# A change to a kernel

A Trainium2 kernel in Tile. Each change is traced through the code before it is run; then its result is given, and at the end why.

## The inputs

From the reference program:

~~~python
D_MODEL = 1024
BATCH = 1
SEQ = 1024
DEPTH = 1
HEAD_DIM = 64
SSM_WIDTH = 3 * D_MODEL // 8
FFT_WIDTH = D_MODEL // 4
ATT_WIDTH = D_MODEL - SSM_WIDTH - FFT_WIDTH
SSM_GROUP = 16
SSM_GROUPS = SSM_WIDTH // SSM_GROUP
SSM_STATE = 64
FFT_HEADS = FFT_WIDTH // HEAD_DIM
N_Q_HEADS = ATT_WIDTH // HEAD_DIM
N_KV_HEADS = 2
GQA_GROUP = N_Q_HEADS // N_KV_HEADS
KV_WIDTH = N_KV_HEADS * HEAD_DIM
IN_WIDTH = SSM_WIDTH + FFT_WIDTH + ATT_WIDTH + 2 * KV_WIDTH
WINDOW = 128
BLOCK = 128
KV_SPAN = 3 * BLOCK
D_FF = ((8 * D_MODEL // 3 + 255) // 256) * 256
DT_MIN = 1e-3
DT_MAX = 1e-1
RMS_EPS = 1e-6
NEG_INF = -1e30
PLE_DIM = 256
A_Q_HEADS = 8
A_KV_HEADS = 2
A_GROUP = A_Q_HEADS // A_KV_HEADS
A_WINDOW = 128
B_HEADS = 8
B_PATTERNS = ((128, 1), (512, 4), (2048, 16))
N_HEADS_TOTAL = A_Q_HEADS + B_HEADS
A_Q = A_Q_HEADS * HEAD_DIM
A_KV = A_KV_HEADS * HEAD_DIM
B_W = B_HEADS * HEAD_DIM
D_IN = A_Q + 2 * A_KV + 3 * B_W
D_MIX = A_Q + B_W
D_FF_2 = 2816
NUM_BUCKETS = 32
def setup_inputs(seed=0):
    out = dict(first_inputs(seed))
    for name, value in second_inputs(seed + 1).items():
        if name != "x":
            out[name + "_2"] = value
    return out
def setup_inputs(seed=0):
    import zlib
    import numpy as np
    out = dict(_drawn_inputs(seed))
    spreads = {}
    factors = {'b_ada': 2.981,
     'lam_re': 64.0,
     'log_dt': 24.352,
     'conv_b': 8.0,
     'ffn1_post_g_2': 3.534,
     'sinks_2': 8.0,
     'ffn2_pre_g_2': 3.091,
     'ffn2_post_g_2': 4.49,
     'ple_pre_g_2': 23.616,
     'lam_im': 8.0,
     'b_re': 8.0,
     'b_im': 8.0,
     'c_re': 8.0,
     'c_im': 8.0,
     'ple_post_g_2': 3.883}
    for name, (base, spread) in spreads.items():
        noise = np.random.default_rng([zlib.crc32(name.encode()), seed]).standard_normal(out[name].shape)
        drawn = base * np.exp(spread * noise) if base else spread * noise
        out[name] = __import__('jax').numpy.asarray(drawn.astype(out[name].dtype))
    for name, factor in factors.items():
        out[name] = (out[name] * factor).astype(out[name].dtype)
    return out
~~~

## The kernel

This version passes the check below. Parts that the changes do not touch are left out, as marked.

~~~python
import numpy as np
import concourse.bass as bass
import concourse.tile as tile
from concourse import mybir
F32 = mybir.dt.float32
F32R = mybir.dt.float32r
I32 = mybir.dt.int32
AF = mybir.ActivationFunctionType
OP = mybir.AluOpType
PSUM = bass.MemoryType.PSUM
DRAM = bass.MemoryType.DRAM
P = 128
D = 1024
NT = 8
# ... lines 15 to 18 left out
class Core:
    def __init__(self, tc, ctx, ident, wbufs=4):
# ... lines 21 to 23 left out
        self.ps = ctx.enter_context(tc.tile_pool(name="ps", bufs=1, space=PSUM))
        self.dr = ctx.enter_context(tc.tile_pool(name="dr", bufs=1, space=DRAM))
        for name, n, bufs in (("ss", 1, 4), ("rs_a", 1, 4), ("rs_i", 1, 4), ("rs_t", 1, 4), ("st0", 48, 2), ("st1", 48, 2)):
            self.g.tile([P, n], I32 if name == "rs_i" else F32, name=name, tag=name, bufs=bufs)
        self.A = [self.g.tile([P, 2, 24], F32, name=f"A{i}") for i in range(2)]
        self.taps = self.g.tile([P, 4, 44], F32, name="taps")
# ... lines 30 to 41 left out
    def raw(self, shape):
        t = self.g.tile([P, D], F32, name="raw", tag="raw", bufs=3)
        n = int(np.prod(shape[1:]))
        v = t[:, :n]
        if len(shape) == 3:
            v = v.rearrange("p (a b) -> p a b", a=shape[1])
        return v
    def split(self, hi, lo, src, eng=None):
        self.nc.scalar.activation(hi, src, AF.Copy)
        (eng or self.nc.vector).tensor_tensor(lo, src, f(hi), op=OP.subtract)
    def load_up(self, w, c0, eng=None):
        nc = self.nc
        r = self.raw([P, 8, P])
        nc.sync.dma_start(r, w[:, c0:c0 + P].rearrange("(k p) n -> p k n", p=P))
        hi = self.g.tile([P, 8, P], F32R, name="wh", tag="wh", bufs=self.wbufs)
        lo = self.g.tile([P, 8, P], F32R, name="wl", tag="wl", bufs=self.wbufs)
        self.split(hi, lo, r, eng)
        return hi, lo
    def wide(self, pool=None, n=0):
        if pool is None:
            return tuple(self.g.tile([P, D], F32R, name=t, tag=t, bufs=self.wbufs) for t in ("wh", "wl"))
        return tuple(pool.tile([P, D], F32R, name=f"{t}{n}") for t in ("wideh", "widel"))
    def load_row(self, pool, ap, mul=1.0):
        t = self.rows.pop(0) if self.rows else pool.tile([P, D], F32, name="row", tag="row", bufs=self.nrows)
        self.nc.sync.dma_start(t, ap.partition_broadcast(P))
        if mul is not None:
            self.nc.vector.tensor_scalar(t, t, mul * RS, None, op0=OP.mult)
        return t
    def hT_tiles(self):
        return [(self.g.tile([P, 8, 512], F32R, name="hh", tag="hh", bufs=2),
                 self.g.tile([P, 8, 512], F32R, name="hl", tag="hl", bufs=2)) for _ in range(2)]
    def mm(self):
        return self.ps.tile([P, 512], F32, name="mm", tag="mm", bufs=6)
    def mm3(self, out, a, b, start=True, stop=True):
        mm = self.nc.tensor.matmul
        mm(out, a[0], b[0], start=start, stop=False)
        mm(out, a[0], b[1], start=False, stop=False)
        mm(out, a[1], b[0], start=False, stop=stop)
    def up(self, out, w, hT, quarter=None):
        c = slice(0, 512) if quarter is None else slice(256 * (quarter % 2), 256 * (quarter % 2) + 256)
        for k in range(8):
            self.mm3(out[:, c], (w[0][:, k], w[1][:, k]), (hT[0][:, k, c], hT[1][:, k, c]), k == 0, k == 7)
    def quarters(self, ws, hT, h):
        ps = [self.mm() for _ in ws]
        for q in (2 * h, 2 * h + 1):
            while self.pend and self.pend[0][0] < 2 * q + 2:
                self.flush(0, 1)
            for p, w in zip(ps, ws):
# ... lines 90 to 92 left out
    def rstd(self, ss):
# ... lines 94 to 99 left out
        t = self.g.tile([P, 1], F32, name="rs_t", tag="rs_t", bufs=4)
        for c in (3.0, 12.0, 768.0):
            v.scalar_tensor_tensor(t, y, s, y, op0=OP.mult, op1=OP.mult)
            v.scalar_tensor_tensor(y, t, c, y, op0=OP.subtract, op1=OP.mult)
        return y
    def tmp(self, pool):
        return pool.tile([P, D], F32, name="tmp", tag=self.tmptag, bufs=self.tmps)
    def places(self, pool, tag, n):
        self.tmptag, self.tmps = tag, n
    def count(self):
        self.counted += 1
        return self.counted
    def meansq(self, x, junk):
        ss = self.g.tile([P, 1], F32, name="ss", tag="ss", bufs=4)
        self.nc.scalar.activation(junk, x, AF.Square, scale=1.0 / 32.0, accum_out=ss)
        return ss
    def scaled(self, y, row):
        ss = self.meansq(y, self.junk)
        self.nc.gpsimd.tensor_tensor(y, y, row, op=OP.mult)
        return self.rstd(ss)
    def norm(self, h, x, row, shift=None):
        ss = self.meansq(x, self.junk)
        if shift is None:
            self.nc.vector.scalar_tensor_tensor(h, x, self.rstd(ss), row, op0=OP.mult, op1=OP.mult)
        else:
            self.nc.gpsimd.tensor_tensor(h, x, row, op=OP.mult)
            self.nc.vector.scalar_tensor_tensor(h, h, self.rstd(ss), shift, op0=OP.mult, op1=OP.add)
    def close(self):
        if self.tail is not None:
            self.tail()
        self.tail = None
    def later(self, i, f):
        self.pend.append((i, f))
    def flush(self, keep=0, most=99):
        while len(self.pend) > keep and most > 0:
            self.pend.pop(0)[1]()
            most -= 1
    def transpose_in(self, h, hT, i):
        nc = self.nc
        hi, lo = hT[i // 4]
        c = slice((i % 4) * P, (i % 4) * P + P)
        for q in range(2):
            tp = self.ps.tile([P, 4, P], F32, name="tp", tag="tp", bufs=2)
            for k in range(4):
                nc.tensor.transpose(tp[:, k], h[:, (4 * q + k) * P:(4 * q + k + 1) * P], self.ident)
# ... lines 145 to 153 stand in the diff
            return fp.tile([P] + shape, dt, name="S", tag="S", bufs=3)
        sums = [big([2, 4, 512], F32R) for _ in range(3)]
        state = {}
        def conv_half(U, p, m, h, edge):
            c0 = h * 512
            w = [taps[:, a, m:m + 1] for a in range(4)]
            nc.scalar.activation(U[:, c0:c0 + 512], p, AF.Identity, bias=w[3], scale=w[1])
            v.scalar_tensor_tensor(U[:, c0 + 1:c0 + 512], p[:, :511], w[0], U[:, c0 + 1:c0 + 512], op0=OP.mult, op1=OP.add)
            v.scalar_tensor_tensor(U[:, c0:c0 + 511], p[:, 1:], w[2], U[:, c0:c0 + 511], op0=OP.mult, op1=OP.add)
            if h == 0:
                v.tensor_copy(edge, p[:, 511:512])
            else:
                v.scalar_tensor_tensor(U[:, 512:513], edge, w[0], U[:, 512:513], op0=OP.mult, op1=OP.add)
                v.scalar_tensor_tensor(U[:, 511:512], p[:, 0:1], w[2], U[:, 511:512], op0=OP.mult, op1=OP.add)
        def piece(j, part, h, p):
            st = state.setdefault(j, {"left": 4})
            st["left"] -= 1
            c = slice(h * 512, h * 512 + 512)
            if taps is not None:
                if part not in st:
                    st[part] = b4()
                    st[part, "e"] = fp.tile([P, 1], F32, name="edge", tag="edge", bufs=4)
                conv_half(st[part], p, j + part * nff, h, st[part, "e"])
                if not st["left"]:
                    s = st[0]
                    nc.scalar.activation(s, s, AF.Gelu_apprx_tanh)
                    v.tensor_tensor(s, s, st[1], op=OP.mult)
            else:
                if "s" not in st:
                    st["s"] = b4()
                s = st["s"]
                if part == 0:
                    nc.scalar.activation(s[:, c], p, AF.Silu)
                else:
                    v.tensor_tensor(s[:, c], s[:, c], p, op=OP.mult)
            if not st["left"]:
                nc.sync.dma_start(hidden[j], s)
        jobs = ((0, 0), (0, 1), (1, 0), (1, 1))
        ws = [k.load_up(w_gu, (j + part * nff) * P) for j, part in jobs]
        for h in range(2):
            for x, ps in zip(jobs, k.quarters(ws, hT, h)):
                piece(*x, h, ps)
        (h0, l0), (h1, l1) = hT
        up, dn = slice(0, 4), slice(4, 8)
        A11, A12, A22, S4 = (h0[:, up], l0[:, up]), (h0[:, dn], l0[:, dn]), (h1[:, dn], l1[:, dn]), (h1[:, up], l1[:, up])
        S1, S2, S3 = [(t[:, 0], t[:, 1]) for t in sums]
        for a in range(0, 4, 2):
            c = slice(a, a + 2)
            x21, x22, x11, x12 = xs = [b4().rearrange("p (a b) -> p a b", a=2) for _ in range(4)]
            for x, (hi, lo) in zip(xs, (S4, A22, A11, A12)):
                pool.tensor_tensor(x, f(hi[:, c]), f(lo[:, c]), op=OP.add)
            v.tensor_tensor(x22, x21, x22, op=OP.add)
            v.tensor_tensor(x21, x11, x21, op=OP.subtract)
            v.tensor_tensor(x11, x22, x11, op=OP.subtract)
            v.tensor_tensor(x12, x12, x11, op=OP.subtract)
            for x, (hi, lo) in ((x22, S1), (x11, S2), (x21, S3), (x12, S4)):
                k.split(hi[:, c], lo[:, c], x)
        def weights(j):
            rg, rv = k.raw([P, 8, P]), k.raw([P, 8, P])
            nc.sync.dma_start(rg, w_gu[:, j * P:j * P + P].rearrange("(k p) n -> p k n", p=P))
            nc.sync.dma_start(rv, w_gu[:, (j + nff) * P:(j + nff) * P + P].rearrange("(k p) n -> p k n", p=P))
            T = b4().rearrange("p (k n) -> p k n", k=8)
            pool.tensor_tensor(T[:, up], rv[:, up], rg[:, up], op=OP.subtract)
            W1 = [w.rearrange("p (k n) -> p k n", k=8) for w in k.wide()]
            k.split(*W1, rg)
            pool.tensor_tensor(T[:, dn], rv[:, dn], T[:, up], op=OP.subtract)
            pool.tensor_tensor(rv[:, up], rv[:, dn], rv[:, up], op=OP.subtract)
            W2 = [w.rearrange("p (k n) -> p k n", k=8) for w in k.wide()]
            k.split(*W2, T)
            W3 = [w.rearrange("p (k n) -> p k n", k=8) for w in k.wide()]
            k.split(*W3, rv)
            pool.tensor_tensor(T[:, up], rg[:, dn], T[:, dn], op=OP.subtract)
            t4 = b4(F32R).rearrange("p (a k n) -> p a k n", a=2, k=4)
            k.split(t4[:, 0], t4[:, 1], T[:, up])
            both = lambda W, c: (W[0][:, c], W[1][:, c])
            return dict(B11=both(W1, up), B21=both(W1, dn), T1=both(W2, up), T2=both(W2, dn), T3=both(W3, up),
                        B22=both(W3, dn), T4=(t4[:, 0], t4[:, 1]))
        def prod(ps, w, x, start):
            for a in range(4):
                for n, (y, z) in enumerate(((0, 0), (0, 1), (1, 0))):
                    nc.tensor.matmul(ps, w[y][:, a], x[z][:, a], start=start and a == 0 and n == 0, stop=a == 3 and n == 2,
                                     skip_group_check=True)
        lo, hi = slice(0, 512), slice(512, 1024)
        def finish_tile(j, A, w, s, V):
            prod(A, w["T4"], A22, False)
            if taps is None:
                nc.scalar.activation(s[:, hi], A, AF.Silu)
                v.tensor_tensor(s[:, hi], s[:, hi], V[:, hi], op=OP.mult)
            else:
                nc.scalar.activation(s[:, hi], A, AF.Copy)
                us = []
                for m, z in ((j, s), (j + nff, V)):
                    u = b4()
                    t = [taps[:, a, m:m + 1] for a in range(4)]
                    nc.scalar.activation(u, z, AF.Identity, bias=t[3], scale=t[1])
                    v.scalar_tensor_tensor(u[:, 1:], z[:, :D - 1], t[0], u[:, 1:], op0=OP.mult, op1=OP.add)
                    v.scalar_tensor_tensor(u[:, :D - 1], z[:, 1:], t[2], u[:, :D - 1], op0=OP.mult, op1=OP.add)
                    us.append(u)
                s = us[0]
# ... lines 253 to 258 stand in the diff
            A, B, C = k.mm(), None, None
            X = b4()
            prod(A, w["B11"], A11, True)
            nc.scalar.activation(X[:, lo], A, AF.Copy)
            if prev is not None:
                finish_tile(*prev)
            s, V = b4(), b4()
            B = k.mm()
            prod(B, w["B21"], A12, True)
            v.tensor_tensor(s[:, lo], B, X[:, lo], op=OP.add)
            if taps is None:
                nc.scalar.activation(s[:, lo], s[:, lo], AF.Silu)
            C = k.mm()
            prod(C, w["T1"], S1, True)
# ... lines 273 to 278 stand in the diff
                v.tensor_tensor(s[:, lo], s[:, lo], V[:, lo], op=OP.mult)
            prod(A, w["T3"], S3, False)
            v.tensor_tensor(V[:, hi], A, X[:, hi], op=OP.add)
            prev = (j, A, w, s, V)
        finish_tile(*prev)
        ys = [big([4, D], F32) for _ in range(2)]
        yacc = [ys[i // 4][:, i % 4] for i in range(NT)]
        def load(j):
            r = k.raw([P, D])
            nc.sync.dma_start(r, hidden[j])
            h = b4(F32R), b4(F32R)
            k.split(*h, r)
            r = k.raw([P, D])
            nc.sync.dma_start(r, w_down[j * P:(j + 1) * P, :])
            w = k.wide()
            k.split(*w, r)
            return h + w
        def down(ready, first, last):
            for i in range(NT):
                t = slice(i * P, i * P + P)
                for n in range(2):
                    c = slice(n * 512, n * 512 + 512)
                    po = k.mm()
                    for a, (hh, hl, wh, wl) in enumerate(ready):
                        k.mm3(po, (hh[:, t], hl[:, t]), (wh[:, c], wl[:, c]), a == 0, a == len(ready) - 1)
                    if first:
                        nc.scalar.activation(yacc[i][:, c], po, AF.Copy)
                    else:
                        v.tensor_tensor(yacc[i][:, c], yacc[i][:, c], po, op=OP.add)
                if last:
# ... lines 309 to 322 stand in the diff
        k.rows = []
def strip(k, pool, dram, width, n, bufs):
    t = pool.tile([P, n], F32, name=f"strip{n}", tag=f"strip{n}", bufs=bufs)
    k.nc.sync.dma_start(t, bass.AP(tensor=dram.tensor, offset=dram.offset + P - 1, ap=[[width - 1, P], [1, n]]))
    return t
class Filler:
    def __init__(self):
        self.jobs = []
        self.unit = -1
    def add(self, gen):
        self.jobs.append(gen)
        return gen
    def step(self):
        try:
            return next(self.jobs[0])
        except StopIteration:
            self.jobs.pop(0)
            return 0.0
    def fill(self, us, last):
        while us > 0 and last in self.jobs:
            us -= self.step()
    def finish(self, gen=None):
        while self.jobs and (gen is None or gen in self.jobs):
            self.step()
class Heads:
    def __init__(self, k, pool):
        self.k, self.pool, self.rest = k, pool, None
    def split_k(self, ps, h, KS, b=None):
        nc = self.k.nc
        c = slice(h * 512, h * 512 + 512)
        for s, a, o in ((0, slice(0, 64), slice(64, 128)), (1, slice(64, 128), slice(0, 64))):
            if b is None:
                nc.scalar.activation(KS[s][a, c], ps[a], AF.Copy)
                nc.vector.tensor_tensor(KS[s][o, c], ps[a], f(KS[s][a, c]), op=OP.subtract)
            else:
                nc.scalar.activation(KS[s][a, c], ps[a], AF.Identity, bias=b[a])
                nc.vector.scalar_tensor_tensor(KS[s][o, c], ps[a], b[a], f(KS[s][a, c]), op0=OP.add, op1=OP.subtract)
    def split_q(self, ps, b=None, copy=None):
        nc = self.k.nc
        H = self.pool.tile([P, 2, 512], F32R, name="qh", tag="qh", bufs=2)
        L = self.pool.tile([P, 2, 512], F32R, name="ql", tag="ql", bufs=2)
        for s, a, o in ((0, slice(0, 64), slice(64, 128)), (1, slice(64, 128), slice(0, 64))):
            for d in (a, o) if copy is None else (a,):
                if b is None:
                    nc.scalar.activation(H[d, s], ps[a], AF.Copy)
                else:
                    nc.scalar.activation(H[d, s], ps[a], AF.Identity, bias=b[a])
            for d in (a, o) if copy is None else (a,):
                if b is None:
                    nc.vector.tensor_tensor(L[d, s], ps[a], f(H[a, s]), op=OP.subtract)
                else:
                    nc.vector.scalar_tensor_tensor(L[d, s], ps[a], b[a], f(H[a, s]), op0=OP.add, op1=OP.subtract)
            if copy is not None:
                copy.tensor_copy(H[o, s], f(H[a, s]))
                copy.tensor_copy(L[o, s], f(L[a, s]))
        return H, L
    def k_tiles(self, tag, bufs):
        return [self.pool.tile([P, D], F32R, name=tag, tag=tag, bufs=bufs) for _ in range(2)]
    def v_half(self, ps, h, V, b=None):
        k, nc = self.k, self.k.nc
        t = self.pool.tile([P, 512], F32, name="vt", tag="vt", bufs=1)
        if b is None:
            nc.scalar.activation(t, ps, AF.Copy)
        else:
            nc.scalar.activation(t, ps, AF.Identity, bias=b)
        tp = k.ps.tile([P, 4, P], F32, name="tp", tag="tp", bufs=2)
        for a in range(4):
            nc.tensor.transpose(tp[:, a], t[:, a * P:(a + 1) * P], k.ident)
        nc.vector.tensor_copy(V[:, 4 * h:4 * h + 4], tp)
    def scores(self, i, Q, K, tiles, strips, off, eng, sink=None, width=1024):
# ... lines 393 to 395 left out
        q = slice((i % 4) * P, (i % 4) * P + P)
# ... lines 397 to 399 left out
        for s in range(2):
            St = pool.tile([P, width], F32, name="S", tag="S", bufs=6)
            S.append(St)
            init = 3.0e38 if sink is None else sink[:, s:s + 1]
            if sink is not None:
                eng[s].tensor_copy(St[:, n:n + 1], sink[:, s:s + 1])
            for c0 in range(0, n, 512):
# ... lines 407 to 410 left out
                p = k.mm()
# ... lines 412 to 416 left out
        ne = n + (sink is not None)
# ... lines 418 to 423 left out
    def output(self, i, S, V, vcol, tiles, done):
        k, nc, pool = self.k, self.k.nc, self.pool
        q = slice((i % 4) * P, (i % 4) * P + P)
        if i % 4 == 0:
            self.po = k.mm()
        po = self.po
        nt = len(tiles)
        def turn(b0):
            nb = min(2, nt - b0)
            tp = k.ps.tile([P, 4, P], F32, name="tp", tag="tp", bufs=2)
            for b in range(nb):
                for s in range(2):
                    nc.tensor.transpose(tp[:, 2 * b + s], S[s][:, (b0 + b) * P:(b0 + b + 1) * P], k.ident)
            PT = pool.tile([P, 4, P], F32, name="PT", tag="PT", bufs=3)
            if (b0 // 2) % 2 == 0:
                nc.scalar.activation(PT[:, :2 * nb], tp[:, :2 * nb], AF.Copy)
            else:
                nc.vector.tensor_copy(PT[:, :2 * nb], tp[:, :2 * nb])
            return b0, nb, PT
        def product(b0, nb, PT):
            for b in range(nb):
                j = b0 + b
                for s in range(2):
                    nc.tensor.matmul(po[s * 64:s * 64 + 64, q], V[:, tiles[j], vcol[s]:vcol[s] + 64], PT[:, 2 * b + s],
                                     start=j == 0, stop=j == nt - 1)
        prev = None
        for b0 in range(0, nt, 2):
            t = turn(b0)
            if prev is None:
# ... lines 453 to 456 left out
        def close():
            product(*prev)
            if i % 4 == 3:
                done(i // 4, po)
        self.rest = close
    def close(self):
        if self.rest is not None:
            self.rest()
        self.rest = None
class Mixture:
    def __init__(self, k, name):
        self.k = k
        self.d = [k.dr.tile([8, P, D], F32, name=f"{name}{a}") for a in range(2)]
    def put(self, pool, kt, h, src):
        c = slice(h * 512, h * 512 + 512)
        t = [pool.tile([P, 512], F32R, name=f"mix{a}", tag=f"mix{a}", bufs=2) for a in range(2)]
        self.k.split(t[0], t[1], src)
# ... lines 474 to 479 left out
WA, WB = 384, 1152
# ... lines 481 to 484 left out
def bias_tables(k, bp, tabs, rel_bias, onehot_a, mask_a, onehot_b, mask_b):
# ... lines 486 to 489 left out
    for a, (oh, mk) in enumerate(((onehot_a, mask_a), (onehot_b, mask_b))):
        tabs.append(k.dr.tile([8, P, (WA, WB)[a]], F32, name=f"tab{a}"))
        row = k.dr.tile([8, (WA, WB)[a]], F32, name=f"tabrow{a}")
        rows.append(row)
        for c0 in range(0, (WA, WB)[a], 384):
# ... lines 495 to 498 left out
            yield
            p = k.mm()
# ... lines 501 to 503 left out
            nc.sync.dma_start(row[:, c0:c0 + 384], m)
    yield
    for a in range(2):
        for h in range(8):
            nc.sync.dma_start(tabs[a][h], rows[a][h].partition_broadcast(P))
            yield
def attention2(k, hT, w_in, b_in, tabA, tabB, sinks, more):
    nc = k.nc
    with k.tc.tile_pool(name="att", bufs=1) as ap:
        H = Heads(k, ap)
# ... lines 514 to 521 left out
        first = {}
        def half(w, h, c0):
            if (c0, h) in first:
                p = first[c0, h]
            else:
                p = k.mm()
                for kk in range(8):
                    k.mm3(p, (w[0][:, kk], w[1][:, kk]), (hT[h][0][:, kk], hT[h][1][:, kk]), kk == 0, kk == 7)
                    yield 0.65, None
            yield 0.0, p
        def keys(name, c0):
            K = H.k_tiles("ks", 4)
            b = bc[:, c0 // P:c0 // P + 1]
            w = loaded.pop(c0, None) or k.load_up(w_in, c0)
            for h in range(2):
                for t, p in half(w, h, c0):
                    if p is not None:
                        H.split_k(p, h, K, b)
                    yield t
            res[name] = K
        def queries(p, h, c0):
            if not h:
                res["w", p] = loaded.pop(c0, None) or k.load_up(w_in, c0)
            for t, ps in half(res["w", p], h, c0):
                if ps is not None:
                    while F.unit < 8 * p - 5 + 4 * h:
                        yield GATE
                    res["q", p, h] = H.split_q(ps, bc[:, c0 // P:c0 // P + 1])
                yield t
        def values(name, c0):
            V = ap.tile([P, 8, P], F32, name="v", tag="v", bufs=2)
            b = bc[:, c0 // P:c0 // P + 1]
            w = loaded.pop(c0, None) or k.load_up(w_in, c0)
            for h in range(2):
                for t, p in half(w, h, c0):
                    if p is not None:
                        H.v_half(p, h, V, b)
                    yield t
            res[name] = V
        need, vals = [], []
        for p in range(4):
            F.add(keys(("k", p), 1280 + p * P))
            q0 = F.add(queries(p, 0, 768 + p * P))
            vals.append(F.add(values(("v", p), 1792 + p * P)))
            need.append((q0, F.add(queries(p, 1, 768 + p * P))))
        F.add(keys("ka", 512))
        vals += [F.add(values("va", 640))] * 4
        for p in range(4, 8):
            q0 = F.add(queries(p, 0, (p - 4) * P))
            need.append((q0, F.add(queries(p, 1, (p - 4) * P))))
# ... lines 572 to 577 left out
        def flush(n):
            while len(pend) > n:
                pend.pop(0)()
        cs = (1280, 768, 1792)
        loaded = {c: k.load_up(w_in, c) for c in cs}
        for h in range(2):
            for c, ps in zip(cs, k.quarters([loaded[c] for c in cs], hT, h)):
                first[c, h] = ps
        k.flush()
        mT = None
        for p in range(8):
# ... lines 589 to 596 left out
            if p == 7:
                F.finish()
                flush(0)
                H.close()
                mT = k.hT_tiles()
                mix.get(mT, slice(4, 8))
                mix.get(mT, slice(0, 3))
            def done(h, po, kt=kt, p=p):
                if p == 7:
                    k.split(mT[h][0][:, kt], mT[h][1][:, kt], po)
                else:
                    mix.put(ap, kt, h, po)
            for i in range(8):
# ... lines 610 to 612 left out
                if p < 4:
                    tiles, off, sink = list(range(i + 1)), 896 - i * P, None
                else:
                    tiles, off, sink = ([i - 1, i], 0, sk[:, 2 * p - 8:2 * p - 6]) if i else ([0], P, sk[:, 2 * p - 8:2 * p - 6])
                S = H.scores(i, Q, K, tiles, st, off, (nc.vector, nc.vector), sink)
# ... lines 618 to 623 left out
                def out(i=i, S=S, p=p, vc=vc, tiles=tiles, done=done):
                    F.finish(vals[p])
                    H.output(i, S, res["v", p] if p < 4 else res["va"], vc, tiles, done)
                pend.append(out)
        M.finish()
        flush(0)
        H.close()
    return mT
def project(k, mT, w, order, prep, finish, nrows):
# ... lines 633 to 635 left out
    with k.tc.tile_pool(name="proj", bufs=1) as pp:
# ... lines 637 to 639 left out
        for kt in order:
            r = k.raw([P, D])
# ... lines 642 to 644 left out
            k.split(wh, wl, r)
            ws[kt] = (wh, wl)
        for i in range(NT):
            t = slice((i % 4) * P, (i % 4) * P + P)
            hi, lo = mT[i // 4]
            y = k.tmp(pp)
            po = [k.mm(), k.mm()]
            for a, kt in enumerate(order):
                for n in range(2):
                    c = slice(n * 512, n * 512 + 512)
                    k.mm3(po[n], (hi[:, kt, t], lo[:, kt, t]), (ws[kt][0][:, c], ws[kt][1][:, c]),
                          a == 0, a == len(order) - 1)
            for n in range(2):
                c = slice(n * 512, n * 512 + 512)
                if bias is None:
                    nc.scalar.activation(y[:, c], po[n], AF.Copy)
                else:
                    nc.vector.tensor_tensor(y[:, c], po[n], bias[:, c], op=OP.add)
# ... lines 663 to 686 left out
def cmul(eng, out, a, b, t, neg_imag=False):
# ... lines 688 to 690 left out
    tt(out[0], t[0], t[1], op=OP.subtract)
    tt(t[0], a[0], b[1], op=OP.mult)
    tt(t[1], a[1], b[0], op=OP.mult)
    if neg_imag:
        eng.scalar_tensor_tensor(out[1], t[0], -1.0, t[1], op0=OP.mult, op1=OP.subtract)
# ... lines 696 to 702 left out
def exp_of(v, new, x):
    c, kf, r, p = new(), new(), new(), new()
    v.tensor_scalar(c, x, -87.0, 88.0, op0=OP.max, op1=OP.min)
    v.tensor_scalar(kf, c, 1.4426950408889634, MAGIC, op0=OP.mult, op1=OP.add)
    v.tensor_scalar(kf, kf, MAGIC, None, op0=OP.subtract)
# ... lines 708 to 710 left out
    i = new(I32)
# ... lines 712 to 715 left out
def sincos_of(v, new, z):
    kf, r, h2, s, c = new(), new(), new(), new(), new()
    v.tensor_scalar(kf, z, 0.15915494309189535, MAGIC, op0=OP.mult, op1=OP.add)
    v.tensor_scalar(kf, kf, MAGIC, None, op0=OP.subtract)
# ... lines 720 to 732 left out
class SSM:
    def __init__(self, k):
        self.k = k
        self.A = k.A
        self.uD = k.dr.tile([3 * P, 8, P], F32, name="uD")
        self.yD = k.dr.tile([3 * P, 8, P], F32, name="yD")
        self.LD = k.dr.tile([NG, 16, 15 * 16], F32, name="LD")
        self.XD = k.dr.tile([2, P, NG * P], F32, name="XD")
# ... lines 741 to 743 left out
    def params(self, SD, pool, lam_re, lam_im, log_dt, b_re, b_im, c_re, c_im, d_skip, diag16):
        k, nc, v = self.k, self.k.nc, self.k.nc.vector
        cnt = [0]
        def new(dt=F32):
            cnt[0] += 1
            return pool.tile([P, NG], dt, name=f"t{cnt[0]}")
        lr, li, ld = new(), new(), new()
        B = [pool.tile([P, NG, 16], F32, name=f"b{i}") for i in range(2)]
# ... lines 752 to 754 left out
        for d in range(2):
            o = slice(d * 64, d * 64 + 64)
# ... lines 757 to 759 left out
        yield
        dt = exp_of(v, new, ld)
        yield
        zr, zi = new(), new()
        v.tensor_tensor(zr, lr, dt, op=OP.mult)
        v.tensor_tensor(zi, li, dt, op=OP.mult)
        er = exp_of(v, new, zr)
        yield
        sn, cs = sincos_of(v, new, zi)
# ... lines 769 to 779 left out
        yield
# ... lines 781 to 785 left out
        nr, den, t = new(), new(), new()
# ... lines 787 to 791 left out
        fr, fi = new(), new()
# ... lines 793 to 798 left out
        v.tensor_tensor(fi, fi, t, op=OP.subtract)
        v.tensor_tensor(fi, fi, den, op=OP.mult)
        yield
        for d in range(2):
            o = slice(d * 64, d * 64 + 64)
            for i, b in enumerate((b_re, b_im)):
                nc.sync.dma_start(B[i][o], b[d].rearrange("g p c -> p g c"))
        for raw, c in zip(raws, (c_re, c_im)):
            for d in range(2):
                nc.sync.dma_start(raw[:, :, d], c.rearrange("(t g) c p -> (g c) t p", t=3))
        nc.sync.dma_start(dg, diag16)
        nc.sync.dma_start(ds, d_skip.rearrange("(g c) -> c g", g=NG))
        yield
# ... lines 812 to 814 left out
        up, dn = slice(0, 64), slice(64, 128)
        exs = []
        for n, (a, b) in enumerate((((7, -1), (0, 1)), ((1, 1), (8, -1)))):
            ex = [pool.tile([P, NG, 8], F32, name=f"ex{n}{i}") for i in range(2)]
            for e, src in zip(ex, (pr, pi)):
                for o, (s0, d) in ((up, a), (dn, b)):
                    sl = src[o, s0:s0 + 8] if d > 0 else src[o, s0 - 7:s0 + 1][:, ::-1]
                    v.tensor_copy(e[o].rearrange("q g s -> q s g"), sl)
            exs.append(ex)
        yield
        bd = [pool.tile([P, NG, 32], F32, name=f"bd{i}") for i in range(2)]
        C = []
        for i, raw in enumerate(raws):
            tp = k.ps.tile([P, 4, P], F32, name="tp", tag="tp", bufs=2)
            for t in range(3):
                nc.tensor.transpose(tp[:, t], raw[:, t].rearrange("r d p -> r (d p)"), k.ident)
            ct = pool.tile([P, NG, 16], F32, name=f"ct{i}")
            nc.vector.tensor_copy(ct.rearrange("q (t g) c -> q t (g c)", t=3), tp[:, :3])
            C.append(ct)
        Cn = pool.tile([P, NG, 16], F32, name="cn")
        v.tensor_scalar(Cn, C[1], -1.0, None, op0=OP.mult)
# ... lines 836 to 843 left out
        def turn(g0, W, XR):
            gs = slice(g0, g0 + 4)
            p = k.mm()
# ... lines 847 to 851 left out
            nc.scalar.activation(Lt, p[:32].rearrange("q (g c) -> q g c", g=4), AF.Copy)
# ... lines 853 to 855 left out
            for i in range(2):
                tp = k.ps.tile([P, 4, P], F32, name="tp", tag="tp", bufs=2)
                for g in range(4):
                    nc.tensor.transpose(tp[:, g], W[i][:, g].rearrange("q s c -> q (s c)"), k.ident)
                St = Sts[:, i]
                nc.scalar.activation(St, tp, AF.Copy)
# ... lines 862 to 864 left out
        def one(g0):
            gs = slice(g0, g0 + 4)
# ... lines 867 to 870 left out
            cmul(v, XR, ex[1], [x[:, gs, None].to_broadcast([P, 4, 8, 16]) for x in C], quad("xt", 1), neg_imag=True)
            Ws.append((g0, W, XR))
        p = k.mm()
        for g in range(NG):
            for i in range(2):
                nc.tensor.matmul(p[:16, g * 16:g * 16 + 16], bb[i][:, g], (C[0], Cn)[i][:, g], start=i == 0, stop=i == 1)
# ... lines 877 to 881 left out
        yield
        one(4)
        yield
        for g0 in range(0, NG, 4):
# ... lines 886 to 888 left out
            yield
# ... lines 890 to 894 left out
    def state_in(self, pool, SD):
        k, nc = self.k, self.k.nc
        Xv = self.X.rearrange("q j r g -> q r g j")
        def load(g0):
            S = pool.tile([P, 2, 4, P], F32, name="S", tag="S", bufs=3)
            for i in range(2):
                nc.gpsimd.dma_start(S[:, i].rearrange("q g c -> q (g c)"), SD[i, :, g0 * P:g0 * P + 512])
            return S
        Ss = [load(g0) for g0 in (0, 4, 8)]
        yield
        for g0 in range(0, NG, 4):
            if g0 >= 4 and g0 + 8 < NG:
                Ss.append(load(g0 + 8))
            S = Ss[g0 // 4]
            for i in range(2):
                p = k.mm()
# ... lines 911 to 913 left out
                nc.scalar.activation(Xv[:64, i, g0:g0 + 4], pv[:64], AF.Copy)
                nc.vector.tensor_copy(Xv[64:, i, g0:g0 + 4], pv[64:, :, ::-1])
                yield 4 * 0.22
# ... lines 917 to 924 left out
    def load_m(self, n):
        M = self.k.raw([P, 8, P])
# ... lines 927 to 930 left out
    def outputs(self, pool, M):
# ... lines 932 to 935 left out
        def load(g0):
            XR = pool.tile([P, 2, 4, P], F32, name="xr", tag="xr", bufs=3)
            for i in range(2):
                nc.sync.dma_start(XR[:, i].rearrange("q g c -> q (g c)"), self.XD[i, :, g0 * P:g0 * P + 512])
            return XR
        ld = [load(0), load(4), load(8)]
        yield
        for g0 in range(0, NG, 4):
            gs = slice(g0, g0 + 4)
            XR = ld[g0 // 4]
            H = pool.tile([P, 2, 4, P], F32, name="H", tag="H", bufs=2)
            nc.vector.memset(H[:64, :, :, 0:1], 0.0)
            nc.vector.memset(H[64:, :, :, e:P], 0.0)
            for i in range(2):
                nc.scalar.activation(H[:64, i, :, 1:], Xv[:64, i, gs, :e], AF.Copy)
                nc.vector.tensor_copy(H[64:, i, :, :e], Xv[64:, i, gs, :e][:, :, ::-1])
            p = k.mm()
            for g in range(4):
                o = p[:, g * P:(g + 1) * P]
                nc.tensor.matmul(o, XR[:, 0, g], H[:, 0, g], start=True, stop=False)
                nc.tensor.matmul(o, XR[:, 1, g], H[:, 1, g], start=False, stop=False)
# ... lines 957 to 959 left out
            nc.scalar.activation(Y[:, g0 % 8:g0 % 8 + 4], p.rearrange("q (g j) -> q g j", g=4), AF.Copy)
            if g0 + 12 < NG:
                ld.append(load(g0 + 12))
# ... lines 963 to 965 left out
    def load_y(self, m):
        y = self.k.raw([P, D])
        self.k.nc.sync.dma_start(y.rearrange("q (t c) -> q t c", t=8), self.yD[m * P:(m + 1) * P])
        return y
class Ada:
    def __init__(self, k, c, w_ada, b_ada):
# ... lines 972 to 976 left out
        self.rows = k.dr.tile([5, D], F32, name="modrows")
    def load(self, j, kt):
        r = self.k.raw([P, D])
        self.k.nc.sync.dma_start(r, self.w[kt * P:(kt + 1) * P, j * D:(j + 1) * D])
        return r
    def by_pe(self, j):
        k, nc = self.k, self.k.nc
        ps = [k.mm(), k.mm()]
        for kt in range(8):
            r = self.load(j, kt)
# ... lines 987 to 989 left out
            yield None
        yield ps
# ... lines 992 to 1000 left out
    def chunk(self, pool, j, gain, tag="acc", bufs=1):
# ... lines 1002 to 1005 left out
        for kt in range(8):
            r = self.load(j, kt)
            nc.vector.scalar_tensor_tensor(acc, r, self.c[:, kt:kt + 1], acc, op0=OP.mult, op1=OP.add)
            yield
        yield
        yield
        b = acc[0:1]
        ps = [k.mm(), k.mm()]
# ... lines 1014 to 1017 left out
        if gain is not None:
            g = k.raw([P, D])[0:1]
# ... lines 1020 to 1025 left out
def mixers1(k, x, ada, p, prep, finish):
# ... lines 1027 to 1030 left out
    SD = k.dr.tile([2, P, NG * P], F32, name="SD")
    ssm = SSM(k)
    def half(w, h):
        ps = k.mm()
        for kk in range(8):
            k.mm3(ps, (w[0][:, kk], w[1][:, kk]), (hT[h][0][:, kk], hT[h][1][:, kk]), kk == 0, kk == 7)
            yield 0.65, None, h
        yield 0.0, ps, h
    def ztile(c0):
        w = k.load_up(p["w_in"], c0)
        for h in range(2):
            yield from half(w, h)
    with tc.tile_pool(name="pre", bufs=1) as pre:
# ... lines 1044 to 1051 left out
        def stats(i):
# ... lines 1053 to 1055 left out
            nc.scalar.activation(t, t, AF.Copy, scale=r)
        def turn(i):
            for q in range(2):
                tp = k.ps.tile([P, 4, P], F32, name="tp", tag="tp", bufs=2)
                for a in range(4):
                    nc.tensor.transpose(tp[:, a], xs[i][:, (4 * q + a) * P:(4 * q + a + 1) * P], k.ident)
                for b in range(2):
                    nc.scalar.activation(xT[i // 4][2 * q + b][:, :, (i % 4) * P:(i % 4) * P + P], tp[:, 2 * b:2 * b + 2], AF.Copy)
# ... lines 1064 to 1066 left out
        for i in range(1, NT):
            next(pe[0])
            load_x(i)
            if i == PAR0:
                next(par)
        for i in range(AHEAD):
            stats(i)
        next(pe[0])
        for i in range(NT):
# ... lines 1076 to 1078 left out
            next(pe[1])
            if i < 6:
                next(par)
        cols = [column(p["g_pre_mix"], "gcol"), column(p["b_ada"][D:2 * D], "sccol"), column(p["b_ada"][:D], "shcol")]
        c = [ada.column(pre, next(g), name) for g, name in zip(pe, ("scale", "shift"))]
# ... lines 1084 to 1089 left out
        for h in range(2):
            hi, lo = hT[h]
            for a in range(8):
# ... lines 1093 to 1097 left out
                k.split(hi[:, a], lo[:, a], t)
            next(par)
# ... lines 1100 to 1102 left out
        for h in range(2):
            for m in range(3):
                for _, ps, _ in half(uw[m], h):
                    pass
                nc.scalar.activation(ut[m][:, :, h * 64:h * 64 + 64], ps.rearrange("q (k s) -> q s k", s=8), AF.Copy)
                if h:
                    ssm.put_u(m, ut[m])
                next(par)
                for _ in range(GN[3 * h + m]):
                    next(gate)
        fw.append(k.load_up(p["w_in"], 384 + P))
        for _, ps0, _ in half(fw[0], 0):
            pass
        for _ in par:
            pass
        for _ in gate:
# ... lines 1119 to 1123 left out
    with tc.tile_pool(name="za", bufs=1) as za:
# ... lines 1125 to 1138 left out
        next(st)
        for m in range(2):
            fh, fl = F[m]
            for h in range(2):
                ps = ps0
                if m or h:
                    for _, ps, _ in half(fw[m], h):
                        pass
                c = slice(h * 512, h * 512 + 512)
                k.split(fh[:, c], fl[:, c], ps)
        for i in range(2):
            pw = k.mm()
            for a in range(2):
                nc.tensor.matmul(pw[:, a * P:a * P + P], cb[:, a], wf[i], start=True, stop=True)
            k.split(wcs[i][0], wcs[i][1], pw[:, :256])
        for _ in st:
# ... lines 1155 to 1157 left out
        for par in range(2):
            acc = [k.mm(), k.mm()]
            for b in range(4):
                px = k.mm()
# ... lines 1162 to 1166 left out
                k.split(xh, xl, px)
                r = k.raw([P, D])
# ... lines 1169 to 1171 left out
                k.split(ch, cl, r)
                for i in range(2):
                    for a in range(2):
                        c = slice(i * 256 + a * P, i * 256 + a * P + P)
                        e = slice(a * 512, a * 512 + 512)
                        k.mm3(acc[i], (xh[:, c], xl[:, c]), (ch[:, e], cl[:, e]), b == 0 and a == 0, b == 3 and a == 1)
                next(tables, None)
                for _ in range(2):
                    next(scale, None)
            for i in range(2):
                if par == 0:
                    nc.scalar.activation(E[i], acc[i], AF.Copy)
                else:
                    y = za.tile([P, 512], F32, name="ff", tag="ff", bufs=1)
                    v.tensor_tensor(y, E[i], acc[i], op=OP.subtract)
# ... lines 1187 to 1189 left out
        for _ in scale:
            pass
    ws, M = {}, []
    def weights(kt):
        r = k.raw([P, D])
        nc.sync.dma_start(r, p["w_out"][kt * P:(kt + 1) * P, :])
        if kt not in ws:
            ws[kt] = k.wide()
        k.split(*ws[kt], r)
    with tc.tile_pool(name="zb", bufs=1) as zb:
        H = Heads(k, zb)
# ... lines 1201 to 1205 left out
        def keys():
            K = H.k_tiles("ks", 2)
            for t, ps, h in ztile(1024):
                if ps is not None:
                    H.split_k(ps, h, K)
                yield t
            res["k"] = K
        def values():
            V = zb.tile([P, 8, P], F32, name="v")
            for t, ps, h in ztile(1152):
                if ps is not None:
# ... lines 1217 to 1274 left out
    def product(i, kts):
        t = slice((i % 4) * P, (i % 4) * P + P)
        hi, lo = mT[i // 4]
        po = [k.mm(), k.mm()]
# ... lines 1279 to 1284 left out
        for n, po in enumerate(product(i, (3, 4, 5, 6))):
# ... lines 1286 to 1289 left out
    with tc.tile_pool(name="zy", bufs=1) as zy:
# ... lines 1291 to 1294 left out
        for _ in ys:
# ... lines 1296 to 1302 left out
    with tc.tile_pool(name="zc", bufs=1) as zc:
        wg = [zc.tile([P, 3, 384], F32R, name=f"wg{i}") for i in range(2)]
        yh = []
        def glu_input(m):
            y = ssm.load_y(m)
            nc.scalar.activation(y, y, AF.Gelu_apprx_tanh)
            yh.append([zc.tile([P, D], F32R, name=f"yh{m}{a}") for a in range(2)])
# ... lines 1310 to 1323 left out
        for m in range(3):
# ... lines 1325 to 1335 left out
            for h in range(2):
                src = y.rearrange("q (t c) -> q c t", t=8)[:, h * 64:h * 64 + 64]
                hi = mT[h][0][:, m].rearrange("q (c t) -> q c t", t=8)
                lo = mT[h][1][:, m].rearrange("q (c t) -> q c t", t=8)
# ... lines 1340 to 1343 left out
    with tc.tile_pool(name="zo", bufs=1) as zo:
# ... lines 1345 to 1389 left out
def embed(k, p_in, w_proj, tile, dest):
# ... lines 1391 to 1398 left out
    for i in range(NT):
# ... lines 1400 to 1402 left out
        tp = k.ps.tile([P, 4, P], F32, name="tp", tag="tp", bufs=2)
# ... lines 1404 to 1409 left out
        for n in range(2):
            c = slice(n * 512, n * 512 + 512)
            po = k.mm()
# ... lines 1413 to 1418 left out
def ple(k, pp, hT, e, w_gate, prep, finish):
# ... lines 1420 to 1432 left out
            w = tuple(pp.tile([P, D], F32R, name=f"wg{kt}", tag="b4", bufs=12) for _ in range(2))
# ... lines 1434 to 1439 left out
    def product(po, i, kts):
        t = slice((i % 4) * P, (i % 4) * P + P)
        hi, lo = hT[i // 4]
# ... lines 1443 to 1446 left out
    def load(i):
        t = pp.tile([P, D], F32, name="e", tag="b4", bufs=12)
        nc.sync.dma_start(t, e[i])
        return t
    es = [load(0), load(1)]
    first = [[k.mm(), k.mm()] for _ in range(3)]
# ... lines 1453 to 1455 left out
    for i in range(NT):
        if i < 3:
            po = first[i]
            product(po, i, range(4, 8))
        else:
            po = [k.mm(), k.mm()]
# ... lines 1462 to 1478 left out
def body(tc, ctx, p, out):
# ... lines 1480 to 1483 left out
    def step(n, rows, last=False, out=None, defer=True):
        new = [k.dr.tile([P, D], F32, name=f"x{n}_{i}") for i in range(NT)]
# ... lines 1486 to 1534 left out
    taps = k.taps
    for a in range(2):
        r = k.raw([P, P])
        nc.vector.memset(r, 0.0)
        for b in range(2):
            src = p["conv_w"][2 * a + b] if 2 * a + b < 3 else p["conv_b"]
            nc.sync.dma_start(r[b * 64:b * 64 + 44], src.rearrange("(m p) -> m p", p=P))
        tp = k.ps.tile([P, 4, P], F32, name="tp", tag="tp", bufs=2)
# ... lines 1543 to 1565 left out
    fin6, _ = step(6, rows6, last=True, out=out)
# ... lines 1567 to 1600 left out
~~~

## The check

Each version is built for the chip and then run in the instruction-level simulator with its race detector on. The run must end, and the outputs must be finite and agree with the reference within bounds. A version can fail by a data race, a semaphore race, a deadlock, NaN or inf, wrong values, a read of memory that it has not written, or a refusal by the build. The simulator fills memory that was never written with NaN and refuses most reads of bytes that still belong to an earlier tile. Tile gives a tile its slot at its first write; tiles of one tag take their slots in the order in which the code first writes them, while other ready work may be reordered; a deadlock over slots is found when the kernel is built.

## Change 1, to the kernel above

~~~diff
--- before.py
+++ after.py
@@ -145,9 +145,13 @@
             self.split(hi[:, 4 * q:4 * q + 4, c], lo[:, 4 * q:4 * q + 4, c], tp)
 def ffn(k, hT, w_gu, w_down, nff, prep, finish, taps=None, then=None):
     nc, v, pool = k.nc, k.nc.vector, k.nc.gpsimd
+    pairs = list(range(2, nff - 2, 2)) if taps is None else []
     with k.tc.tile_pool(name="ffn", bufs=1) as fp:
         k.places(fp, "b4", 12)
         hidden = k.dr.tile([nff, P, D], F32, name=f"hidden{k.count()}")
+        if pairs:
+            hsum = k.dr.tile([2 * len(pairs), P, D], F32, name=f"hsum{k.count()}")
+            wsum = k.dr.tile([2 * len(pairs), P, D], F32, name=f"wsum{k.count()}")
         def b4(dt=F32):
             return fp.tile([P, D], dt, name="b4", tag="b4", bufs=12)
         def big(shape, dt):
@@ -253,6 +257,25 @@
                 nc.scalar.activation(s, s, AF.Gelu_apprx_tanh)
                 v.tensor_tensor(s, s, us[1], op=OP.mult)
             nc.sync.dma_start(hidden[j], s)
+            if pairs:
+                made[j] = s
+        made = {}
+        def hidden_sums(j):
+            a, b = made.pop(j), made.pop(j + 1)
+            for o, x, y, op in ((b[:, hi], a[:, hi], b[:, hi], OP.add), (a[:, hi], a[:, lo], a[:, hi], OP.subtract),
+                                (a[:, lo], b[:, hi], a[:, lo], OP.subtract), (b[:, lo], b[:, lo], a[:, lo], OP.subtract)):
+                v.tensor_tensor(o, x, y, op=op)
+            nc.sync.dma_start(hsum[j - 2], a)
+            nc.sync.dma_start(hsum[j - 1], b)
+        def weight_sums(j):
+            a, b = b4(), b4()
+            nc.sync.dma_start(a, w_down[j * P:(j + 1) * P, :])
+            nc.sync.dma_start(b, w_down[(j + 1) * P:(j + 2) * P, :])
+            for o, x, y in ((a[:, lo], a[:, hi], a[:, lo]), (a[:, hi], b[:, hi], a[:, hi]),
+                            (b[:, hi], b[:, hi], a[:, lo]), (b[:, lo], b[:, lo], b[:, hi])):
+                v.tensor_tensor(o, x, y, op=OP.subtract)
+            nc.sync.dma_start(wsum[j - 2], a)
+            nc.sync.dma_start(wsum[j - 1], b)
         prev = None
         for j in range(2, nff):
             w = weights(j)
@@ -273,6 +296,10 @@
             nc.scalar.activation(X[:, hi], C, AF.Copy)
             prod(A, w["T2"], S2, False)
             nc.scalar.activation(X[:, lo], A, AF.Copy)
+            if j % 2 == 0 and j - 4 in pairs:
+                weight_sums(j - 4)
+            if j % 2 == 1 and j - 3 in pairs:
+                hidden_sums(j - 3)
             prod(C, w["B22"], S4, False)
             v.tensor_tensor(V[:, lo], C, X[:, lo], op=OP.add)
             if taps is None:
@@ -309,14 +336,73 @@
                     finish(fp, i, yacc[i])
                     if i >= 4:
                         k.flush(2, 1)
-        n = nff - 4
+        def sources(name, j):
+            row = lambda x: w_down[x * P:(x + 1) * P]
+            p = j - 2
+            return {1: (hidden[j][:, lo], row(j)[:, lo]), 2: (hidden[j + 1][:, lo], row(j + 1)[:, lo]),
+                    3: (hsum[p + 1][:, lo], row(j + 1)[:, hi]), 4: (hidden[j + 1][:, hi], wsum[p + 1][:, lo]),
+                    5: (hsum[p + 1][:, hi], wsum[p][:, lo]), 6: (hsum[p][:, lo], wsum[p + 1][:, hi]),
+                    7: (hsum[p][:, hi], wsum[p][:, hi])}[name]
+        def blocks():
+            for js in groups:
+                for name in (1, 2, 5, 3, 6, 7, 4):
+                    H = k.g.tile([P, 4, D], F32R, name="hh", tag="hh", bufs=2)
+                    L = k.g.tile([P, 4, D], F32R, name="hl", tag="hl", bufs=2)
+                    r = []
+                    for m, j in enumerate(js):
+                        x = k.raw([P, D]) if m == 0 else b4()
+                        for c, src in zip((lo, hi), sources(name, j)):
+                            nc.sync.dma_start(x[:, c], src)
+                        h, l = (H[:, m], L[:, m]) if m < 4 else k.wide()
+                        k.split(h, l, x)
+                        r.append(((h[:, lo], l[:, lo]), (h[:, hi], l[:, hi])))
+                    yield r
+        def group(first):
+            def chain(banks, h, c, start, new):
+                ops = next(ahead)
+                for i, po in enumerate(banks):
+                    t = slice(i * P, i * P + P)
+                    for m, (x, y) in enumerate(ops):
+                        for z, (a, b) in enumerate(((0, 0), (0, 1), (1, 0))):
+                            nc.tensor.matmul(po, x[a][:, t], y[b], start=start and m == 0 and z == 0,
+                                             stop=m == len(ops) - 1 and z == 2, skip_group_check=True)
+                    y = yacc[i + 4 * h][:, c]
+                    if first and new:
+                        nc.scalar.activation(y, po, AF.Copy)
+                    else:
+                        v.tensor_tensor(y, y, po, op=OP.add)
+            def others():
+                return [k.mm() for _ in range(2)] + [
+                    k.ps.tile([P, 4, P], F32, name="tp", tag="tp", bufs=2).rearrange("p a b -> p (a b)") for _ in range(2)]
+            U = [k.mm() for _ in range(4)]
+            chain(U, 0, lo, True, True)
+            chain(others(), 0, lo, True, False)
+            C = others()
+            chain(C, 1, hi, True, True)
+            chain(C, 0, hi, False, True)
+            chain(U, 0, hi, False, False)
+            chain(U, 1, hi, False, False)
+            chain(U, 1, lo, False, True)
+        groups = [pairs[:len(pairs) // 2], pairs[len(pairs) // 2:]] if pairs else []
+        if pairs:
+            def one_ahead(g):
+                was = next(g)
+                for x in g:
+                    yield was
+                    was = x
+                yield was
+            ahead = one_ahead(blocks())
+            for a in range(2):
+                group(a == 0)
+        plain = [j for j in range(nff) if j - j % 2 not in pairs]
+        n = len(plain) - 4
         for j in range(0, n, 2):
-            down([load(j), load(j + 1)], j == 0, False)
+            down([load(j) for j in plain[j:j + 2]], j == 0, False)
         rows = big([4, D], F32)
         k.rows = [rows[:, a] for a in range(3)]
         k.junk = rows[:, 3]
         prep(fp)
-        down([load(j) for j in range(n, nff)], False, True)
+        down([load(j) for j in plain[n:]], False, True)
         k.close()
         if then is not None:
             then(fp)
~~~

### Trace

Step 1. The diff, hunk by hunk.
- Head of `ffn`: `pairs`, plus DRAM tiles `hsum` and `wsum`, each `2 * len(pairs)` rows of [P, D].
- `finish_tile` and after: `made[j] = s` keeps a b4 tile. `hidden_sums` and `weight_sums` work on b4 tiles and write `hsum` and `wsum` by `nc.sync` DMA.
- Main loop: calls of both helpers, gated by `j`.
- Tail: `sources`, `blocks`, `group` and `one_ahead`. They use tags "hh"/"hl" (2 slots each), raw, b4, wh/wl, and PSUM tags mm (6) and tp (2). `plain` replaces the old range for `down`.

Step 2. The sizes. `D_FF` is ((2730 + 255) // 256) * 256 = 2816, and `D_FF_2` is 2816, so `nff` is 22. With `taps is None`, `range(2, nff - 2, 2)` gives 2, 4, ..., 18, nine pairs. `hsum` and `wsum` have 18 rows, and the indices `j - 2` and `j - 1` run from 0 to 17. All are in bounds.

Step 3. Is the algebra of `hidden_sums` right? Name A11 = a lo, A12 = b lo, A21 = a hi, A22 = b hi (halves are tokens). The four operations give b hi = A21 + A22 = S1, a hi = A11 - A21 = S3, a lo = S1 - A11 = S2, b lo = A12 - S2 = S4. Each source is still unmodified where the original is wanted. All operands are SBUF F32 on the Vector engine with equal start partitions, so they are legal.

Step 4. `weight_sums`: a lo = B12 - B11 = T1, a hi = B22 - B12 = T3, b hi = B22 - T1 = T2, b lo = B21 - T2. `sources` then pairs 5 with S1·T1, 6 with S2·T2, 7 with S3·T3, 3 with S4·B22 and 4 with A22·(B21 - T2). These are the seven products wanted.

Step 5. Do the chains consume them in the right order? The names come as 1, 2, 5, 3, 6, 7, 4.
- P1 goes to U and is copied to the low tokens, low columns. P2 is added there.
- P5 goes to C and is written at the high tokens, high columns. P3 joins C, which is written at the low tokens, high columns.
- P6 joins U and is added to that quarter, giving P1 + P6 + P5 + P3.
- P7 joins U and is added to the high/high quarter, giving P1 + P6 + P7 + P5.
- The signed P4 joins U and is written at high tokens, low columns.

All four quarters are right, and each is first written before it is added to.

Step 6. PSUM. U holds 4 mm slots and `others()` takes 2 mm and 2 tp, eight banks in all. A chain resumes with `start=False` after a read of its bank. The Trainium skill's PSUM page says a later matmul without the clearing flag adds where the bit is set, that only TensorE changes the bits, and that a synchronised read in the middle of a group is allowed. No other tile shares the bank, so nothing clears those bits in between.

Step 7. Can the "hh"/"hl" slots lock? [P, 4, D] and [P, 8, 512] are both 16 KiB per partition. Blocks 0 and 1 take the two hT slots after the last `prod(A, w["T4"], A22, False)`. `one_ahead` writes block 2 only after chain 0 in code order, so its slot has been released by earlier instructions. For the group of five, m = 4 takes one `k.wide()` pair, and at most two such blocks are alive. There are 14 blocks and 14 `next(ahead)` calls. No cycle appears here.

Step 8. b4 slots with `made`. At iteration 7, before `finish_tile(6)`, the live tiles are s4, s5, s6, V6, the two t4 tiles, T7 and X7: eight. At iteration 6 around `weight_sums(2)`, they are s4, s5, s6, t4, X, a and b, with V to follow. Both stay within 12 slots drawn from a free pool, so a waiting tile finds a free slot.

Step 9. Which trips write `hsum`? The gate is `if j % 2 == 1 and j - 3 in pairs`. First trip j = 5 does pair 2, and `made[3]` was set by `finish_tile(3)` in iteration 4. A middle trip j = 13 does pair 10. The last trip j = 21 does pair 18, and `made[19]` was set in iteration 20. All 18 rows of `hsum` are written.

Step 10. Which trips write `wsum`? The gate is `if j % 2 == 0 and j - 4 in pairs`, inside `for j in range(2, nff)`.
- j = 2 gives -2 and j = 4 gives 0, neither in `pairs`.
- j = 6 gives pair 2, rows 0 and 1.
- j = 12 gives pair 8, rows 6 and 7.
- j = 20 gives pair 16, rows 14 and 15.

Pair 18 would need j = 22, and the loop ends at 21. Is there another call, after the loop or in the tail? The lines after the loop are `finish_tile(*prev)` and `ys = [...]`, and the tail hunk contains no `weight_sums`. The calls printed in the diff are the only ones, as the function is new. Rows 16 and 17 of `wsum` are therefore never written.

Step 11. Are those rows read? `groups` is [2, 4, 6, 8] and [10, 12, 14, 16, 18]. In the second group, m = 4 has j = 18 and p = 16. Name 5 reads `wsum[16][:, lo]`, name 6 `wsum[17][:, hi]`, name 7 `wsum[16][:, hi]`, and name 4 `wsum[17][:, lo]`. Each goes by `nc.sync.dma_start(x[:, c], src)` into a b4 tile, then through `split` into a matmul that feeds `yacc`. The build has no cause to stop. The bytes have no writer on any schedule.

Step 12. The remaining places. `plain` is [0, 1, 20, 21], so `n` is 0, the loop does not run, and the last `down` adds these four onto a written `yacc`. Under `taps`, `pairs` is empty and the old path is kept. A call that passes no taps lies in lines left out, but the default and the Silu branches show that this path is used.

Step 13. Weighing. The arithmetic, the PSUM chains and the slots hold. The certain fault is the missing `weight_sums(18)`: the second group loads rows 16 and 17 of `wsum`, which nothing wrote. The simulator fills such memory with NaN, so if the read itself is not reported, NaN would follow in `yacc`. The read comes first, so the forecast is a read of never-written memory, with NaN as the nearest alternative.

Verdict before the run: it reads memory that it has not written, or goes out of bounds (chance of passing: 3 in 100).

### Result

The version produced NaN or inf.

~~~text
NonfiniteError: wsum4_10369 has 65536 nan elements, 100%
~~~

## Trying a fix

Steps 10 and 11 found this fault. The 65536 NaN elements in `wsum4_10369` are one [128, 512] half row, the size that `sources` reads from rows 16 and 17. The gate must reach pair 18 before the loop ends; a lag of 2 does so at j = 20.

~~~diff
--- before.py
+++ after.py
@@ -297,6 +297,6 @@
             prod(A, w["T2"], S2, False)
             nc.scalar.activation(X[:, lo], A, AF.Copy)
-            if j % 2 == 0 and j - 4 in pairs:
-                weight_sums(j - 4)
+            if j % 2 == 0 and j - 2 in pairs:
+                weight_sums(j - 2)
             if j % 2 == 1 and j - 3 in pairs:
                 hidden_sums(j - 3)
~~~

With the lag of 2 the even trips 4 to 20 serve pairs 2 to 18, so all 18 rows of `wsum` are written before the tail. Trip 4 now takes two b4 tiles as well, beside s2 and s3 in place of s4 and s5, so the load on the 12 slots matches that of the other even trips. The remaining risk is a fault in the later chains, such as rounding or a race, that the NaN hid. Chance of passing: 88 in 100.

The patched version passed the check.

The run confirms that all 18 rows of `wsum` now have a writer, and that no second fault lay behind the NaN; the patched version was not run on a chip. The patch cures the fault. It keeps the whole change, moves the weight sums of pairs 2 to 16 two trips earlier, and gives pair 18 its call at trip 20. `hidden_sums` needs no like repair, since trip 21 already reaches pair 18.

## Why change 1 failed

A row of a DRAM tile that is read needs a writer before the read. That rows 16 and 17 had none follows from the code, and the NaN from the stated fill of unwritten memory. Before the change the tail's `load` read only `hidden`, with a row written for every j, and the input `w_down`.

A run on a chip would be harmed too: whatever bytes lay in those rows would enter the matmuls (not run).

The trace in hindsight. Step 10 decided it by comparing the last trip with the last pair, and step 11 followed the unwritten rows to their loads. Both hold.

Step 13 left open whether the read would be reported or NaN would travel on to `yacc`. The message settles that: it names `wsum` itself as NaN, so the unwritten read is reported as non-finite data. Step 13's first forecast, a read of never-written memory, therefore missed the recorded class; its nearest alternative, NaN, is the result.

Step 12 rested on a call in left-out lines for the path without taps; the message, naming a `wsum` tile, confirms that path runs. The algebra, PSUM and slot steps are supported by the patched version's simulator pass, whose only difference is the gate and argument of `weight_sums`.

To carry over. Where a change spreads producer calls over the trips of an existing loop with a lag, such as `j - 4 in pairs`, list the indices that the calls serve from the first trip to the last, and check that every index the consumer reads is among them or is written elsewhere before the read.
